# A change to a kernel

A Trainium2 kernel in Tile for eight cores. Each change is traced through the code before it is run; then its result is given, and at the end why.

## The inputs

From the reference program:

~~~python
D_MODEL = 1024
BATCH = 1
SEQ = 2048
DEPTH = 1
N_META = 16
HEAD_DIM = 64
N_HEADS = D_MODEL // HEAD_DIM
N_KV_HEADS = N_HEADS // 4
GQA_GROUP = N_HEADS // N_KV_HEADS
WINDOW = 128
ATTN_BLOCK = 128
ROPE_THETA = 500000.0
ROPE_DIM = HEAD_DIM // 4
ML_HEADS = 4
ML_V_DIM = D_MODEL // ML_HEADS
ML_QK_DIM = ML_V_DIM // 2
ML_CHUNK = 64
CONV_WIDTH = 4
RMS_EPS = 1e-6
LN_EPS = 1e-6
NEG_BIG = -1e30
ATTN_WIDTH = N_HEADS * HEAD_DIM
KV_WIDTH = N_KV_HEADS * HEAD_DIM
ML_QK_WIDTH = ML_HEADS * ML_QK_DIM
ML_WIDTH = ML_HEADS * ML_V_DIM
SPLIT_SIZES = (ATTN_WIDTH, KV_WIDTH, KV_WIDTH, ATTN_WIDTH,
               2 * ML_QK_WIDTH, ML_WIDTH, ML_HEADS, ML_HEADS, ML_WIDTH, ML_WIDTH,
               D_MODEL, D_MODEL)
IN_WIDTH = sum(SPLIT_SIZES)
SPLIT_POINTS = tuple(int(c) for c in np.cumsum(SPLIT_SIZES)[:-1])
kernel_name = "hybrid_swa_sink_mlstm_gated_merge"
_drawn_inputs = setup_float32
def setup_float32(seed: int = 0) -> dict:
    key = jax.random.key(0)
    ks = jax.random.split(key, 16)
    nrm = jax.random.normal
    x = nrm(ks[0], (BATCH, SEQ, D_MODEL), jnp.float32)
    meta_tokens = nrm(ks[1], (N_META, D_MODEL), jnp.float32)
    norm_pre = 1.0 + 0.01 * nrm(ks[2], (DEPTH, D_MODEL), jnp.float32)
    w_in = nrm(ks[3], (DEPTH, D_MODEL, IN_WIDTH), jnp.float32) * D_MODEL ** -0.5
    attn_sinks = 0.5 * nrm(ks[4], (DEPTH, N_HEADS), jnp.float32)
    conv_w = nrm(ks[5], (DEPTH, CONV_WIDTH, 2 * ML_QK_WIDTH), jnp.float32) * CONV_WIDTH ** -0.5
    conv_b = 0.01 * nrm(ks[6], (DEPTH, 2 * ML_QK_WIDTH), jnp.float32)
    i_bias = 0.1 * nrm(ks[7], (DEPTH, ML_HEADS), jnp.float32)
    f_bias = 3.0 + 3.0 * jax.random.uniform(ks[8], (DEPTH, ML_HEADS), jnp.float32)
    mlstm_gate_bias = jnp.concatenate([i_bias, f_bias], axis=-1)
    mlstm_head_norm = 1.0 + 0.01 * nrm(ks[9], (DEPTH, ML_WIDTH), jnp.float32)
    w_attn_out = nrm(ks[10], (DEPTH, ATTN_WIDTH, D_MODEL), jnp.float32) * ATTN_WIDTH ** -0.5
    w_mlstm_out = nrm(ks[11], (DEPTH, ML_WIDTH, D_MODEL), jnp.float32) * ML_WIDTH ** -0.5
    w_out = nrm(ks[12], (DEPTH, D_MODEL, D_MODEL), jnp.float32) * D_MODEL ** -0.5
    norm_post = 1.0 + 0.01 * nrm(ks[13], (DEPTH, D_MODEL), jnp.float32)
    return {"x": x, "meta_tokens": meta_tokens, "norm_pre": norm_pre, "w_in": w_in,
            "attn_sinks": attn_sinks, "conv_w": conv_w, "conv_b": conv_b,
            "mlstm_gate_bias": mlstm_gate_bias, "mlstm_head_norm": mlstm_head_norm,
            "w_attn_out": w_attn_out, "w_mlstm_out": w_mlstm_out, "w_out": w_out,
            "norm_post": norm_post}
def setup_float32(seed=0):
    import zlib
    import numpy as np
    out = dict(_drawn_inputs(seed))
    spreads = {}
    factors = {'norm_pre': 3.849,
     'attn_sinks': 64.0,
     'conv_b': 64.0,
     'mlstm_head_norm': 51.111,
     'norm_post': 43.069}
    for name, (base, spread) in spreads.items():
        noise = np.random.default_rng([zlib.crc32(name.encode()), seed]).standard_normal(out[name].shape)
        drawn = base * np.exp(spread * noise) if base else spread * noise
        out[name] = __import__('jax').numpy.asarray(drawn.astype(out[name].dtype))
    for name, factor in factors.items():
        out[name] = (out[name] * factor).astype(out[name].dtype)
    return out
def setup_inputs():
    return {k: jnp.asarray(v).astype(jnp.bfloat16) for k, v in setup_float32(0).items()}
~~~

## The kernel

This version passes the check below. Parts that the changes do not touch are left out, as marked.

~~~python
import contextlib
import numpy as np
import ml_dtypes
from concourse import bass, mybir
from concourse.libnrt import PhysicalAddress, get_dma_mask_from_physical, logical_to_physical_core_id
BF = mybir.dt.bfloat16
F32 = mybir.dt.float32
AF = mybir.ActivationFunctionType
ALU = mybir.AluOpType
AX = mybir.AxisListType
NPBF = ml_dtypes.bfloat16
D = 1024
NT = 400
M0, H0, O0 = 125, 141, 144
# ... lines 15 to 18 left out
GROUPS = [list(range(8))]
HV = 129
# ... lines 21 to 23 left out
WB = (272, 275)
def input_shard_spec():
    return {}
def _tables():
    inv = (500000.0 ** (-np.arange(0, 16, 2, dtype=np.float32) / np.float32(16))).astype(np.float32)
    pc = np.zeros((8, 128, 2 * NT + WB[0] + WB[1]), np.float32)
    pc[:, :, 0:NT] = 1.0
# ... lines 31 to 34 left out
    for c in range(8):
# ... lines 36 to 39 left out
        for h in range(2):
            for half in range(2):
                r = h * 64 + half * 8
                pc[c, r : r + 8, 0:NT] = np.cos(ang)
                pc[c, r : r + 8, NT : 2 * NT] = np.sin(ang)
# ... lines 45 to 47 left out
        pc[c, :, o : o + 125] = m0[:, 0:125]
        pc[c, :, o + 141 : o + 272] = m0[:, 125:256]
        o += WB[0]
        pc[c, :, o + 16 : o + 19] = NEG
        pc[c, :, o + 19 : o + 275] = m1
# ... lines 53 to 59 left out
    cf = np.concatenate([np.eye(128), trin], axis=1).astype(np.float32)
    sc = np.zeros((8, 128, 8), np.float32)
    for c in range(8):
        sc[c, :, 0] = 1.0 if c == 0 else 0.0
        sc[c, :, 1] = 0.0 if c == 0 else 1.0
        sc[c, :, 2 + c // 2] = 1.0
    sel4 = np.zeros((4, 4 * 128), np.float32)
    for h in range(4):
        sel4[h, h * 128 : (h + 1) * 128] = 1.0
    return pc, cb, cf, sc, sel4
def _route(arm, rank):
    phys = logical_to_physical_core_id(arm.logical - arm.logical % 8 + rank, arm.node_id_4)
    pa = PhysicalAddress.from_phys(phys, node_id=arm.node_id_4)
    return pa, get_dma_mask_from_physical(arm.pa.phys, phys)
def kernel(tc, ins, outs):
    nc = tc.nc
    V, S, G, T = nc.vector, nc.scalar, nc.gpsimd, nc.tensor
    out = outs[0]
    x = ins["x"]
    w_in = ins["w_in"]
    meta = ins["meta_tokens"]
    pc_np, cb_np, cf_np, sc_np, sel4_np = _tables()
    t_pc = nc.inline_tensor(pc_np.astype(NPBF), name="t_pc")
    t_cb = nc.inline_tensor(cb_np.astype(NPBF), name="t_cb")
    t_cf = nc.inline_tensor(cf_np, name="t_cf")
    t_sc = nc.inline_tensor(sc_np, name="t_sc")
    t_sel4 = nc.inline_tensor(sel4_np, name="t_sel4")
    pid = nc.sync.partition_id()
    with contextlib.ExitStack() as st:
        cst = st.enter_context(tc.tile_pool(name="cst", bufs=1))
        act = st.enter_context(tc.tile_pool(name="act", bufs=1))
# ... lines 91 to 131 stand in the diff
        nc.sync.dma_start(
# ... lines 133 to 141 stand in the diff
        gpost = cst.tile([128, D], BF, name="gpost")
        wz = wk.tile([128, 512], BF, name="wz", tag="junk")
        V.memset(wz[:], 0.0)
# ... lines 145 to 158 stand in the diff
        gpre, ghead, cvb, cvw = prm[:, 0:8], prm[:, 8:16], prm[:, 16:24], prm[:, 24:56]
        uT = act.tile([128, 8, NT], BF, name="uT")
        def norm_tile(xt, n, col, on_act):
            ss = wk.tile([128, 1], F32, name="ss")
            junk = wk.tile([128, D], BF, name="junk", tag="junk")
            if on_act:
                S.activation(junk[:n], xt[:n], AF.Square, accum_out=ss[:n])
# ... lines 166 to 173 stand in the diff
            for k in range(8):
                T.transpose(pt[:, k, 0:n], xs[:n, k * 128 : (k + 1) * 128], idb[0:n, 0:n])
            return pt
        def put_uT(pt, n, col):
# ... lines 178 to 189 stand in the diff
        cvqb = cst.tile([128, 4], F32, name="cvqb")
        V.tensor_scalar(cvqb[:], prm[:, 16:20], SQ, None, ALU.mult)
        cvqw = cst.tile([128, 4, 4], F32, name="cvqw")
        V.tensor_scalar(cvqw[:], prm[:, 24:56].rearrange("p (i a) -> p i a", a=8)[:, :, 0:4], SQ, None, ALU.mult)
        gbf = cst.tile([36, 1], F32, name="gbf")
        V.tensor_copy(gbf[:], gb[:])
        hb = wk.tile([128, 8, 3], F32, name="hb")
        V.tensor_scalar(hb[:], uT[:, :, H0:O0], sc[:, 1:2], None, ALU.mult)
        V.scalar_tensor_tensor(uT[:, :, H0:O0], uT[:, :, H0 - 3 : H0], sc[:, 0:1], hb[:], ALU.mult, ALU.add)
        def projT(ps, w, lsl, c0, n):
            for k in range(8):
                T.matmul(ps, w[:, k, lsl], uT[:, k, c0 : c0 + n], start=(k == 0), stop=(k == 7))
        def projN(ps, t0, tn, w, csl):
            for k in range(8):
                T.matmul(ps, uT[:, k, t0 : t0 + tn], w[:, k, csl], start=(k == 0), stop=(k == 7))
        vx = act.tile([128, 2, 4, 2, 130], BF, name="vx")
        V.memset(vx[:, :, :, :, 128:130], 1.0)
        wg = cst.tile([128, 8, 36], BF, name="wg36")
# ... lines 208 to 210 left out
        def put_v(ci, w):
            for ti in range(2):
                ps = pmm.tile([128, 512], F32, name="ps", tag="mm")
                projN(ps[:], O0 + 128 * ti, 128, w, slice(0, 512))
                S.copy(
                    vx[:, ti, 2 * ci : 2 * ci + 2, :, 0:128], ps[:].rearrange("p (h u v) -> p h u v", h=2, u=2)
                )
        psg = pmm.tile([36, NK], F32, name="psg", tag="mm")
        projT(psg[:], wg, slice(0, 36), M0, NK)
# ... lines 220 to 222 left out
        for h in range(4):
            ps = pmm.tile([128, 512], F32, name="ps", tag="mm")
            projT(ps[:, 0:NK], wmk, slice(h * 128, (h + 1) * 128), M0, NK)
            S.copy(rawk[:, h, 3:278], ps[:, 0:NK])
# ... lines 227 to 229 left out
        psm = pmm.tile([128, 512], F32, name="ps", tag="mm")
        projN(psm[0:16, 0:128], M0, 16, wmvs, slice(0, 128))
        S.copy(vms[:, 0:128], psm[0:16, 0:128])
        rows = act.tile([4, 5, NK], F32, name="rows", tag="gB")
        li, fr, fa, lf, arow = (rows[:, i, :] for i in range(5))
        V.tensor_scalar(li, psg[0:4], gbf[0:4], None, ALU.add)
        V.tensor_scalar(fr, psg[32:36], gbf[32:36], None, ALU.add)
        V.scalar_tensor_tensor(fa, fr, -1.0, fr, ALU.mult, ALU.max)
        S.activation(fa, fa, AF.Exp, scale=-1.0)
        S.activation(fa, fa, AF.Ln, bias=1.0)
# ... lines 240 to 242 left out
        onesr = cst.tile([4, 256], F32, name="onesr")
        V.memset(onesr[:], 1.0)
        brow = act.tile([4, NK], F32, name="brow")
        crow = act.tile([4, NK], F32, name="crow")
        for c0, n in ((0, 16), (19, 256)):
            sl = slice(c0, c0 + n)
            V.tensor_tensor_scan(brow[:, sl], onesr[:, 0:n], lf[:, sl], 0.0, ALU.mult, ALU.add)
            V.tensor_tensor(arow[:, sl], li[:, sl], brow[:, sl], ALU.subtract)
            V.tensor_tensor_scan(crow[:, sl], arow[:, sl], arow[:, sl], -3.0e38, ALU.max, ALU.max)
# ... lines 252 to 258 stand in the diff
        V.tensor_copy(cols[:, 0:2, :], pcol[:, 0:2, :])
        V.tensor_copy(cols[0:16, 2, :], pcol[0:16, 2, :])
        dg = act.tile([4, 16], F32, name="dg")
        V.tensor_scalar(dg[:, 0:4], idf[0:4, 0:4], crow[:, 274:275], None, ALU.mult)
# ... lines 263 to 269 stand in the diff
        wst = act.tile([128, 3, 4], F32, name="wst")
        for ti in range(2):
            V.tensor_tensor(wst[:, ti, :], cols[:, ti, 0:4], AB[:, 0:4], ALU.subtract)
        V.tensor_tensor(wst[0:16, 2, :], cols[0:16, 2, 0:4], AB[0:16, 8:12], ALU.subtract)
        S.activation(wst[:, 0:2, :], wst[:, 0:2, :], AF.Exp)
        S.activation(wst[0:16, 2, :], wst[0:16, 2, :], AF.Exp)
        V.tensor_tensor(wst[0:16, 2, :], wst[0:16, 2, :], sc[0:16, 2:6], ALU.mult)
        m0a = act.tile([128, 4], F32, name="m0a")
        V.tensor_tensor(m0a[:], AB[:, 8:12], AB[:, 12:16], ALU.add)
        V.tensor_tensor(m0a[:], m0a[:], sc[:, 2:6], ALU.mult)
        Mc = act.tile([128, 9], F32, name="Mc")
        V.tensor_reduce(Mc[:, 0:1], m0a[:], AX.X, ALU.add)
        kT = act.tile([128, 4, NK], BF, name="kT")
        cw = cvw.rearrange("p (i a) -> p i a", a=8)
        for h in range(4):
            acc = wk.tile([128, NK], F32, name="acc", tag="acc")
            acc2 = wk.tile([128, NK], F32, name="acc2", tag="acc2")
            G.tensor_scalar(
                acc[:], rawk[:, h, 0:275], cw[:, 0, 4 + h : 5 + h], cvb[:, 4 + h : 5 + h], ALU.mult, ALU.add
            )
            V.scalar_tensor_tensor(acc2[:], rawk[:, h, 1:276], cw[:, 1, 4 + h : 5 + h], acc[:], ALU.mult, ALU.add)
            V.scalar_tensor_tensor(acc[:], rawk[:, h, 2:277], cw[:, 2, 4 + h : 5 + h], acc2[:], ALU.mult, ALU.add)
            V.scalar_tensor_tensor(acc2[:], rawk[:, h, 3:278], cw[:, 3, 4 + h : 5 + h], acc[:], ALU.mult, ALU.add)
            th = wk.tile([128, NK], F32, name="th", tag="th")
            S.activation(th[:], acc2[:], AF.Tanh, scale=0.5)
            V.scalar_tensor_tensor(kT[:, h, :], th[:], 1.0, acc2[:], ALU.add, ALU.mult)
        kw = act.tile([128, 3, 4, 128], BF, name="kw", tag="kw")
        for ti, (c0, n) in enumerate(((19, 128), (147, 128), (0, 16))):
            pk = ptp.tile([128, 4, 128], BF, name="pk", tag="tp")
            for h in range(4):
                T.transpose(pk[:n, h, :], kT[:, h, c0 : c0 + n], idb)
            V.tensor_tensor(
                kw[:n, ti], pk[:n], wst[:n, ti, :].unsqueeze(2).to_broadcast([n, 4, 128]), ALU.mult
            )
        pay = act.tile([128, 8, P1], BF, name="pay", tag="pay")
# ... lines 305 to 317 stand in the diff
        S.copy(Cs[:, 0, :], pmt[:])
        got = act.tile([128, 8, P1], BF, name="got")
        with tc.collective(replica_groups=GROUPS, shared_outs=[got[:]], sems=1) as cc:
            (recv,) = cc.sems
            inc = cc.remote_dma_broadcast_einops(got[:], pay[:], remote_sem=recv, rearrange="R P S F -> S P R F")
            cc.wait_inc(recv, inc, acquire=[got[:]])
        wkv = load_w(w_in, C_AK, 512, "wkv")
        nc.sync.dma_start(out=pcb[:], in_=t_pc[bass.ds(pid, 1), :, :].rearrange("a p f -> (a p) f"))
        kr = act.tile([128, 4, NT], BF, name="kr")
        def rope(dsts, src, cs, ncol):
            pr = pmm.tile([128, 512], F32, name="pr", tag="mm")
            T.matmul(pr[:, 0:ncol], rot, src, start=True, stop=True)
            tmp = wk.tile([128, NT], BF, name="rtmp", tag="rtmp")
            V.tensor_tensor(tmp[:, 0:ncol], pr[:, 0:ncol], sinb[:, cs : cs + ncol], ALU.mult)
            tmc = wk.tile([128, NT], BF, name="rtmc", tag="rtmc")
            G.tensor_tensor(tmc[:, 0:ncol], src, cosb[:, cs : cs + ncol], ALU.mult)
            for dst, rs_ in dsts:
                V.tensor_tensor(dst, tmc[rs_, 0:ncol], tmp[rs_, 0:ncol], ALU.add)
        lo, hi = slice(0, 64), slice(64, 128)
        for g2 in range(2):
            ps = pmm.tile([128, 512], F32, name="ps", tag="mm")
            projT(ps[:, 0:NT], wkv, slice(g2 * 128, (g2 + 1) * 128), 0, NT)
            ks = wk.tile([128, NT], BF, name="ks", tag="ks")
            S.copy(ks[:], ps[:, 0:NT])
            ge, go = 2 * g2, 2 * g2 + 1
# ... lines 343 to 354 stand in the diff
        for hd in range(4):
            i = hd % 2
            S.copy(
                vaB[32 * hd : 32 * hd + 19, :, hd // 2, i * 64 : i * 64 + 64],
                psM[0:19, 0:256].rearrange("p (g d) -> p g d", g=4),
            )
        wq = [load_w(w_in, C_AQ + 512 * i, 512, f"wq{i}") for i in range(2)]
        qr = act.tile([128, 8, 256], BF, name="qr", tag="gA")
        for ct in range(8):
            ps = pmm.tile([128, 512], F32, name="ps", tag="mm")
            projT(ps[:, 0:256], wq[ct // 4], slice((ct % 4) * 128, (ct % 4 + 1) * 128), O0, 256)
            qs = wk.tile([128, 256], BF, name="qs", tag="qs")
            S.copy(qs[:], ps[:, 0:256])
            rope([(qr[:, ct, :], slice(0, 128))], qs[:], O0, 256)
        azs = act.tile([128, 8, 256], BF, name="azs", tag="gB")
        def silu2(dst, ps, n):
            th = wk.tile([128, 256], BF, name="thz", tag="thz")
            S.activation(th[:, 0:n], ps, AF.Tanh, scale=0.5)
            V.scalar_tensor_tensor(dst, th[:, 0:n], 1.0, ps, ALU.add, ALU.mult)
        waz = [load_w(w_in, C_AZ + 512 * i, 512, f"waz{i}") for i in range(2)]
        for ct in range(8):
            ps = pmm.tile([128, 512], F32, name="ps", tag="mm")
            projT(ps[:, 0:256], waz[ct // 4], slice((ct % 4) * 128, (ct % 4 + 1) * 128), O0, 256)
            silu2(azs[:, ct, :], ps[:, 0:256], 256)
        gotf = got[:].rearrange("p r f -> p (r f)").bitcast(F32).rearrange("p (r f) -> p r f", r=8)
        gA, gB = gotf[:, :, 65], gotf[:, :, 66]
        V.tensor_tensor_scan(Mc[:, 1:9], gA, gB, Mc[:, 0:1], ALU.max, ALU.add)
# ... lines 382 to 386 left out
        S.activation(w12[:], w12[:], AF.Exp)
# ... lines 388 to 391 left out
        for j in range(7):
            G.tensor_scalar(Cs[:, j + 1, :], got[:, j, 0:HV], w12[:, 1, j : j + 1], None, ALU.mult)
            V.scalar_tensor_tensor(
                Cs[:, j + 1, :], Cs[:, j, :], w12[:, 0, j : j + 1], Cs[:, j + 1, :], ALU.mult, ALU.add
            )
        S.copy(snd[:, :, 0:HV], Cs[:])
        cin = act.tile([128, 8, P2], BF, name="cin")
        with tc.collective(replica_groups=GROUPS, shared_outs=[cin[:]], sems=1) as cc:
            (recv,) = cc.sems
            inc = cc.remote_dma_broadcast_einops(cin[:], snd[:], remote_sem=recv, rearrange="R P S F -> S P R F")
            cc.wait_inc(recv, inc, acquire=[cin[:]])
        cinf = cin[:].rearrange("p r f -> p (r f)").bitcast(F32).rearrange("p (h u f) -> p h u f", h=4, u=2)
        atz = act.tile([128, 8, 256], BF, name="atz")
# ... lines 405 to 477 stand in the diff
            ps = pmm.tile([128, 512], F32, name="ps", tag="mm")
            projT(ps[:, 0:259], wmq, slice(h * 128, (h + 1) * 128), H0, 259)
            rq = wk.tile([128, 259], BF, name="rq", tag="ks")
            S.copy(rq[:], ps[:, 0:259])
            a1 = wk.tile([128, 256], F32, name="a1", tag="acc")
            a2 = wk.tile([128, 256], F32, name="a2", tag="acc2")
            G.tensor_scalar(a1[:], rq[:, 0:256], cvqw[:, 0, h : h + 1], cvqb[:, h : h + 1], ALU.mult, ALU.add)
            V.scalar_tensor_tensor(a2[:], rq[:, 1:257], cvqw[:, 1, h : h + 1], a1[:], ALU.mult, ALU.add)
            V.scalar_tensor_tensor(a1[:], rq[:, 2:258], cvqw[:, 2, h : h + 1], a2[:], ALU.mult, ALU.add)
            V.scalar_tensor_tensor(a2[:], rq[:, 3:259], cvqw[:, 3, h : h + 1], a1[:], ALU.mult, ALU.add)
            th = wk.tile([128, NK], F32, name="th", tag="th")
            S.activation(th[:, 0:256], a2[:], AF.Tanh, scale=0.5 / SQ)
            V.scalar_tensor_tensor(qT[:, h, :], th[:, 0:256], 1.0, a2[:], ALU.add, ALU.mult)
        def gate(c0, name):
            tg = act.tile([128, 2, D], BF, name=name)
            for ci in range(2):
                w = load_w(w_in, c0 + 512 * ci, 512, f"w_{name}{ci}")
                for t in range(2):
                    ps = pmm.tile([128, 512], F32, name="ps", tag="mm")
                    projN(ps[:], O0 + 128 * t, 128, w, slice(0, 512))
                    S.activation(tg[:, t, ci * 512 : (ci + 1) * 512], ps[:], AF.Tanh, scale=0.5)
            return tg
        to = gate(C_MO, "to")
        mzs = act.tile([128, 8, 256], BF, name="mzs")
        wmz = [load_w(w_in, C_MZ + 512 * i, 512, f"wmz{i}") for i in range(2)]
        for ct in range(8):
            ps = pmm.tile([128, 512], F32, name="ps", tag="mm")
            projT(ps[:, 0:256], wmz[ct // 4], slice((ct % 4) * 128, (ct % 4 + 1) * 128), O0, 256)
            silu2(mzs[:, ct, :], ps[:, 0:256], 256)
            G.tensor_scalar(mzs[:, ct, :], mzs[:, ct, :], ghead[:, ct : ct + 1], None, ALU.mult)
        tga = gate(C_GA, "tga")
        tgm = gate(C_GM, "tgm")
        m_in = cinf[:, :, 0, 65]
        fl = act.tile([128, 2, 4], F32, name="fl")
        V.tensor_tensor(fl[:], cols[:, 0:2, 64:68], m_in.unsqueeze(1).to_broadcast([128, 2, 4]), ALU.max)
        V.tensor_tensor(fl[:], fl[:], cols[:, 0:2, 32:36], ALU.add)
        V.tensor_scalar(fl[:], fl[:], -1.0, 80.0, ALU.mult, ALU.min)
        S.activation(fl[:], fl[:], AF.Exp)
# ... lines 516 to 522 stand in the diff
            wi = wk.tile([128, 256], BF, name="wi", tag="qs")
            S.activation(wi[:], g0[:, h, :], AF.Exp, bias=mi, scale=-1.0)
            V.tensor_tensor(qw[:, h, :], qT[:, h, :], wi[:], ALU.mult)
        hmz = act.tile([128, 8, 256], BF, name="hmz")
        d8 = act.tile([128, 2, 4], F32, name="d8")
        mv = act.tile([128, 2, 4, 2], F32, name="mv")
        for t in range(2):
            ts_ = slice(t * 128, (t + 1) * 128)
            z4 = act.tile([128, 4, 256], BF, name=f"z4{t}", tag=("pay", "raw")[t])
            for h in range(4):
                sT = []
                for s_ in range(t + 1):
                    a_s = cols[:, s_, h : h + 1]
                    ga_ = wk.tile([128, 128], F32, name="ga_", tag="ga")
                    if s_ == t:
                        V.scalar_tensor_tensor(ga_[:], g0[:, h, ts_], a_s, trin, ALU.max, ALU.add)
                    else:
# ... lines 540 to 553 stand in the diff
                pn2 = pn[:].rearrange("p (u v) -> p u v", u=2)
                S.activation(d8[:, t, h : h + 1], pn[:, 128:129], AF.Abs)
                V.scalar_tensor_tensor(
                    z4[:, h, :].rearrange("p (u v) -> p u v", u=2),
                    to[:, t, h * 256 : (h + 1) * 256].rearrange("p (u v) -> p u v", u=2),
                    1.0, pn2[:, :, 0:128], ALU.add, ALU.mult,
                )
# ... lines 561 to 565 left out
            V.reciprocal(r[:], d8[:, t])
# ... lines 567 to 569 left out
            V.tensor_scalar(vr[:], vr[:], 4e-6, None, ALU.add)
            rs4 = wk.tile([128, 4], F32, name="rs4", tag="rs4")
            G.tensor_tensor(rs4[:], vr[:], mhalf[:, 0:4], ALU.pow)
            V.tensor_tensor(rs4[:], rs4[:], r[:], ALU.mult)
            hn = wk.tile([128, D], BF, name="hn", tag="xs")
# ... lines 575 to 579 left out
            ph = ptp.tile([128, 8, 128], BF, name="ph", tag="tp")
            for ct in range(8):
                T.transpose(ph[:, ct, :], hn[:, ct * 128 : (ct + 1) * 128], idb)
            V.tensor_tensor(hmz[:, :, ts_], ph[:], mzs[:, :, ts_], ALU.mult)
        nc.sync.dma_start(out=gpost[:], in_=ins["norm_post"][0, :].partition_broadcast(128))
        m1 = act.tile([128, 2, D], BF, name="m1", tag="gB")
        def ynat(src, w, t):
            ps = pmm.tile([128, 512], F32, name="ps", tag="mm")
            for k in range(8):
                T.matmul(ps[:], src[:, k, t * 128 : (t + 1) * 128], w[:, k, :], start=(k == 0), stop=(k == 7))
            return ps
        for half in range(2):
            w = load_w(ins["w_attn_out"], 512 * half, 512, f"wao{half}")
            for t in range(2):
                ps = ynat(atz, w, t)
                hs = slice(half * 512, (half + 1) * 512)
                V.scalar_tensor_tensor(m1[:, t, hs], tga[:, t, hs], 1.0, ps[:], ALU.add, ALU.mult)
# ... lines 597 to 606 stand in the diff
                hs = slice(half * 512, (half + 1) * 512)
                ps = ynat(hmz, wym[half], t)
                tm = wk.tile([128, 512], BF, name="tm", tag="tm")
                V.scalar_tensor_tensor(tm[:], tgm[:, t, hs], 1.0, ps[:], ALU.add, ALU.mult)
                V.tensor_tensor(tm[:], tm[:], m1[:, t, hs], ALU.add)
# ... lines 612 to 659 stand in the diff
~~~

## The check

Each version is built for the chip and then run in the instruction-level simulator with its race detector on. The run must end, and the outputs must be finite and agree with the reference within bounds. A version can fail by a data race, a semaphore race, a deadlock, NaN or inf, wrong values, a read of memory that it has not written, or a refusal by the build. The simulator fills memory that was never written with NaN and refuses most reads of bytes that still belong to an earlier tile. Tile gives a tile its slot at its first write; tiles of one tag take their slots in the order in which the code first writes them, while other ready work may be reordered; a deadlock over slots is found when the kernel is built.

## Change 1, to the kernel above

~~~diff
--- before.py
+++ after.py
@@ -91,41 +91,42 @@
         big = st.enter_context(tc.tile_pool(name="big", bufs=1))
         wp = st.enter_context(tc.tile_pool(name="wp", bufs=5))
         wk = st.enter_context(tc.tile_pool(name="wk", bufs=2))
-        pmm = st.enter_context(tc.tile_pool(name="pmm", bufs=3, space=bass.MemoryType.PSUM))
-        pat = st.enter_context(tc.tile_pool(name="pat", bufs=3, space=bass.MemoryType.PSUM))
+        pmm = st.enter_context(tc.tile_pool(name="pmm", bufs=2, space=bass.MemoryType.PSUM))
+        pS = st.enter_context(tc.tile_pool(name="pS", bufs=2, space=bass.MemoryType.PSUM))
+        pO = st.enter_context(tc.tile_pool(name="pO", bufs=2, space=bass.MemoryType.PSUM))
         ptp = st.enter_context(tc.tile_pool(name="ptp", bufs=2, space=bass.MemoryType.PSUM))
         xo = [act.tile([128, D], BF, name=f"xo{t}") for t in range(2)]
-        xh = act.tile([128, D], BF, name="xh", tag="ot0")
-        xm = act.tile([16, D], BF, name="xm", tag="ot1")
+        xh = act.tile([128, D], BF, name="xh", tag="xh")
+        xm = act.tile([16, D], BF, name="xm", tag="xm")
         pb = ((pid * 2 + 15) % 16) * 128
         cb = cst.tile([128, 256], BF, name="cb")
         idb, rot = cb[:, 0:128], cb[:, 128:256]
         cf = cst.tile([128, 256], F32, name="cf")
         idf, trin = cf[:, 0:128], cf[:, 128:256]
         sc = cst.tile([128, 8], F32, name="sc")
+        par = cst.tile([56, 128], BF, name="par")
+        gb = cst.tile([36, 1], BF, name="gb")
+        V.memset(gb[:], 0.0)
         nc.sync.dma_start(out=xo[0][:], in_=x[0, bass.ds(pid * 256, 128), :])
         nc.sync.dma_start(out=xo[1][:], in_=x[0, bass.ds(pid * 256 + 128, 128), :])
         nc.scalar.dma_start(out=cb[:], in_=t_cb[:, :])
+        G.dma_start(out=par[0:8, :], in_=ins["norm_pre"][0, :].rearrange("(a b) -> a b", b=128))
+        G.dma_start(out=par[24:56, :], in_=ins["conv_w"][0, :, :].rearrange("i (a b) -> (i a) b", b=128))
         nc.sync.dma_start(out=xh[0:125, :], in_=x[0, bass.ds(pb, 125), :])
         nc.scalar.dma_start(out=xh[125:128, :], in_=meta[0:3, :])
+        nc.scalar.dma_start(out=par[8:16, :], in_=ins["mlstm_head_norm"][0, :].rearrange("(a b) -> a b", b=128))
         nc.sync.dma_start(out=xm[13:16, :], in_=x[0, bass.ds(pb + 125, 3), :])
         nc.scalar.dma_start(out=xm[0:13, :], in_=meta[3:16, :])
-        par = cst.tile([56, 128], BF, name="par")
-        G.dma_start(out=par[0:8, :], in_=ins["norm_pre"][0, :].rearrange("(a b) -> a b", b=128))
-        G.dma_start(out=par[8:16, :], in_=ins["mlstm_head_norm"][0, :].rearrange("(a b) -> a b", b=128))
-        G.dma_start(out=par[16:24, :], in_=ins["conv_b"][0, :].rearrange("(a b) -> a b", b=128))
-        G.dma_start(out=par[24:56, :], in_=ins["conv_w"][0, :, :].rearrange("i (a b) -> (i a) b", b=128))
-        gb = cst.tile([36, 1], BF, name="gb")
-        V.memset(gb[:], 0.0)
-        G.dma_start(out=gb[0:4, :], in_=ins["mlstm_gate_bias"][0, 0:4].unsqueeze(1))
-        G.dma_start(out=gb[32:36, :], in_=ins["mlstm_gate_bias"][0, 4:8].unsqueeze(1))
-        G.dma_start(out=cf[:], in_=t_cf[:, :])
+        nc.scalar.dma_start(out=par[16:24, :], in_=ins["conv_b"][0, :].rearrange("(a b) -> a b", b=128))
+        nc.scalar.dma_start(out=gb[0:4, :], in_=ins["mlstm_gate_bias"][0, 0:4].unsqueeze(1))
+        nc.scalar.dma_start(out=gb[32:36, :], in_=ins["mlstm_gate_bias"][0, 4:8].unsqueeze(1))
+        nc.sync.dma_start(out=sc[:], in_=t_sc[bass.ds(pid, 1), :, :].rearrange("a p f -> (a p) f"))
         def load_w(src, c0, n, name):
             w = wp.tile([128, 8, n], BF, name=name, tag="w")
             nc.sync.dma_start(out=w[:], in_=src[0, :, c0 : c0 + n].rearrange("(k p) c -> p k c", p=128))
             return w
         wmv1 = load_w(w_in, C_MV + 512, 520, "wmv1")
-        nc.sync.dma_start(out=sc[:], in_=t_sc[bass.ds(pid, 1), :, :].rearrange("a p f -> (a p) f"))
+        nc.scalar.dma_start(out=cf[:], in_=t_cf[:, :])
         wmk = load_w(w_in, C_MK, 512, "wmk")
         wmv0 = load_w(w_in, C_MV, 512, "wmv0")
         wmvs = act.tile([128, 8, 128], BF, name="wmvs", tag="gA")
@@ -133,9 +134,9 @@
             out=wmvs[:], in_=w_in[0, :, bass.ds(C_MV + pid * 128, 128)].rearrange("(k p) c -> p k c", p=128)
         )
         sel4 = cst.tile([4, 512], F32, name="sel4")
-        G.dma_start(out=sel4[:], in_=t_sel4[:, :])
+        nc.scalar.dma_start(out=sel4[:], in_=t_sel4[:, :])
         sink = cst.tile([128, 16], BF, name="sink")
-        G.dma_start(out=sink[:], in_=ins["attn_sinks"][0, :].partition_broadcast(128))
+        nc.scalar.dma_start(out=sink[:], in_=ins["attn_sinks"][0, :].partition_broadcast(128))
         pcb = cst.tile([128, 2 * NT + WB[0] + WB[1]], BF, name="pcb")
         cosb, sinb = pcb[:, 0:NT], pcb[:, NT : 2 * NT]
         masks = (pcb[:, 2 * NT : 2 * NT + WB[0]], pcb[:, 2 * NT + WB[0] :])
@@ -145,14 +146,12 @@
         onec = cst.tile([128, 1], F32, name="onec")
         V.memset(onec[:], 1.0)
         lnw = wk.tile([128, 1], F32, name="lnw", tag="rs")
-        S.activation(lnw[:], onec[:], AF.Ln)
+        S.activation(lnw[:], onec[:], AF.Exp)
         pw = pmm.tile([128, 512], F32, name="pw", tag="mm")
         for _ in range(9):
             T.matmul(pw[:], wz[:, 0:128], wz[:], start=True, stop=True)
         mhalf = cst.tile([128, 4], F32, name="mhalf")
         V.memset(mhalf[:], -0.5)
-        epsr = cst.tile([128, 1], F32, name="epsr")
-        V.memset(epsr[:], 1e-6)
         ones_c = cst.tile([4, 128], F32, name="ones_c")
         V.memset(ones_c[:], 1.0)
         prm = cst.tile([128, 56], F32, name="prm")
@@ -166,8 +165,8 @@
             else:
                 V.scalar_tensor_tensor(junk[:n], xt[:n], 1.0, xt[:n], ALU.mult, ALU.mult, accum_out=ss[:n])
             rs = wk.tile([128, 1], F32, name="rs")
-            S.activation(rs[:n], ss[:n], AF.Ln, bias=epsr[:n], scale=1.0 / D)
-            S.activation(rs[:n], rs[:n], AF.Exp, scale=-0.5)
+            V.tensor_scalar(ss[:n], ss[:n], 1.0 / D, 1e-6, ALU.mult, ALU.add)
+            G.tensor_tensor(rs[:n], ss[:n], mhalf[:n, 0:1], ALU.pow)
             xs = wk.tile([128, D], BF, name="xs", tag="xs")
             V.tensor_scalar(xs[:n], xt[:n], rs[:n], None, ALU.mult)
             pt = ptp.tile([128, 8, 128], BF, name="pt", tag="tp")
@@ -178,12 +177,12 @@
             V.tensor_tensor(
                 uT[:, :, col : col + n], pt[:, :, 0:n], gpre.unsqueeze(2).to_broadcast([128, 8, n]), ALU.mult
             )
-        pt0 = norm_tile(xo[0], 128, O0, True)
-        pp = pat.tile([128, 56], BF, name="pp", tag="at")
+        pt0 = norm_tile(xo[0], 128, O0, False)
+        pp = pO.tile([128, 56], BF, name="pp", tag="o")
         T.transpose(pp[:], par[:], idb[0:56, 0:56])
         V.tensor_copy(prm[:], pp[:])
         put_uT(pt0, 128, O0)
-        put_uT(norm_tile(xo[1], 128, O0 + 128, False), 128, O0 + 128)
+        put_uT(norm_tile(xo[1], 128, O0 + 128, True), 128, O0 + 128)
         put_uT(norm_tile(xh, 128, 0, True), 128, 0)
         put_uT(norm_tile(xm, 16, 128, True), 16, 128)
         SQ = 0.25 * 128.0**-0.5
@@ -252,7 +251,7 @@
             V.tensor_copy(R3[0:4, sl], arow[:, sl])
             V.tensor_copy(R3[32:36, sl], brow[:, sl])
             V.tensor_copy(R3[64:68, sl], crow[:, sl])
-        pcol = pat.tile([128, 3, 68], F32, name="pcol", tag="at")
+        pcol = pO.tile([128, 3, 68], F32, name="pcol", tag="o")
         for ti, (t0, tn) in enumerate(((19, 128), (147, 128), (0, 16))):
             T.transpose(pcol[:tn, ti, :], R3[:, t0 : t0 + tn], idf[0:68, 0:68])
         cols = act.tile([128, 3, 68], F32, name="cols")
@@ -263,7 +262,7 @@
         V.tensor_scalar(dg[:, 4:8], idf[0:4, 0:4], brow[:, 274:275], None, ALU.mult)
         V.tensor_scalar(dg[:, 8:12], idf[0:4, 0:4], crow[:, 15:16], 0.0, ALU.mult, ALU.max)
         V.tensor_scalar(dg[:, 12:16], idf[0:4, 0:4], brow[:, 15:16], None, ALU.mult)
-        pab = pat.tile([128, 16], F32, name="pab", tag="at")
+        pab = pO.tile([128, 16], F32, name="pab", tag="o")
         T.matmul(pab[:], ones_c[:], dg[:], start=True, stop=True)
         AB = act.tile([128, 16], F32, name="AB")
         V.tensor_copy(AB[:], pab[:])
@@ -305,13 +304,13 @@
         payf = pay[:].rearrange("p r f -> p (r f)").bitcast(F32).rearrange("p (h u f) -> p h u f", h=4, u=2)
         V.memset(payf[:, :, :, 64:65], 0.0)
         for h in range(4):
-            pc = pat.tile([128, 2 * HV], F32, name="pc", tag="at")
+            pc = pO.tile([128, 2 * HV], F32, name="pc", tag="o")
             for ti in range(2):
                 T.matmul(pc[:], kw[:, ti, h, :], vx[:, ti, h, :, 0:HV], start=(ti == 0), stop=(ti == 1))
             S.copy(pay[:, 2 * h : 2 * h + 2, 0:HV], pc[:].rearrange("p (u v) -> p u v", u=2))
         for u in range(2):
             V.tensor_copy(payf[:, :, u, 65:67], AB[:, 0:8].rearrange("p (a h) -> p h a", a=2))
-        pmt = pat.tile([128, HV], F32, name="pmt", tag="at")
+        pmt = pO.tile([128, HV], F32, name="pmt", tag="o")
         for h in range(4):
             T.matmul(pmt[:], kw[0:16, 2, h, :], vms[:, 0:HV], start=(h == 0), stop=(h == 3))
         Cs = act.tile([128, 8, HV], F32, name="Cs", tag="Cs")
@@ -343,12 +342,12 @@
             rope([(kr[lo, ge, :], lo), (kr[hi, go, :], hi)], ks[:], 0, NT)
             V.tensor_copy(kr[hi, ge, :], kr[lo, ge, :])
             V.tensor_copy(kr[lo, go, :], kr[hi, go, :])
-        va = act.tile([128, 3, 256], BF, name="va")
+        va = act.tile([128, 3, 256], BF, name="va", tag="xm")
         for ti, (t0, tn) in enumerate(((0, 125), (O0, 128), (O0 + 128, 128))):
             ps = pmm.tile([128, 512], F32, name="ps", tag="mm")
             projN(ps[:tn, 0:256], t0, tn, wkv, slice(256, 512))
             S.copy(va[:tn, ti, :], ps[:tn, 0:256])
-        vaB = act.tile([128, 4, 2, 128], BF, name="vaB")
+        vaB = act.tile([128, 4, 2, 128], BF, name="vaB", tag="xh")
         G.memset(vaB[:], 0.0)
         psM = pmm.tile([128, 512], F32, name="ps", tag="mm")
         projN(psM[0:19, 0:256], M0, 19, wkv, slice(256, 512))
@@ -405,73 +404,81 @@
         pMs = [act.tile([128, 4, 32], BF, name=f"pM{i}") for i in range(2)]
         for i in range(2):
             V.memset(pMs[i][:], 0.0)
-        for b in range(2):
+        def att_scores(b, g):
             W = WB[b]
             k0 = 0 if b == 0 else M0
             bs = slice(b * 128, (b + 1) * 128)
+            sm = wk.tile([128, 4, 276], F32, name="sm", tag="sm")
+            mx = wk.tile([128, 4], F32, name="mx", tag="mx")
+            for hd in range(4):
+                ct = 2 * g + hd // 2
+                hs_ = slice((hd % 2) * 64, (hd % 2) * 64 + 64)
+                pss = pS.tile([128, 275], F32, name="pss", tag="s")
+                T.matmul(pss[:, 0:W], qr[hs_, ct, bs], kr[hs_, g, k0 : k0 + W], start=True, stop=True)
+                V.tensor_tensor_reduce(
+                    sm[:, hd, 0:W], pss[:, 0:W], masks[b], 1.0, -3.0e38, ALU.add, ALU.max, mx[:, hd : hd + 1]
+                )
+            nm = wk.tile([128, 4], F32, name="nm", tag="nm")
+            sk = sink[:, 4 * g : 4 * g + 4]
+            V.scalar_tensor_tensor(nm[:], mx[:], 0.125, sk, ALU.mult, ALU.max)
+            V.tensor_scalar(nm[:], nm[:], -1.0, None, ALU.mult)
+            es = wk.tile([128, 4], F32, name="es", tag="es")
+            V.tensor_tensor(es[:], sk, nm[:], ALU.add)
+            return sm, nm, es
+        def att_rest(b, g, sm, nm, es):
+            W = WB[b]
+            bs = slice(b * 128, (b + 1) * 128)
             chunks = ((125, 0, 0), (128, 144, 1)) if b == 0 else ((128, 19, 1), (128, 147, 2))
             mo = 125 if b == 0 else 0
-            for g in range(4):
-                sm = wk.tile([128, 4, 276], F32, name="sm", tag="sm")
-                mx = wk.tile([128, 4], F32, name="mx", tag="mx")
+            den = wk.tile([128, 4], F32, name="den", tag="den")
+            p = wk.tile([128, 4, 276], BF, name="p", tag="p")
+            S.activation(es[:], es[:], AF.Exp)
+            for hd in range(4):
+                S.activation(
+                    p[:, hd, 0:W], sm[:, hd, 0:W], AF.Exp, bias=nm[:, hd : hd + 1], scale=0.125,
+                    accum_out=den[:, hd : hd + 1],
+                )
+            V.tensor_tensor(den[:], den[:], es[:], ALU.add)
+            rd = wk.tile([128, 4], F32, name="rd", tag="rd")
+            V.reciprocal(rd[:], den[:])
+            pM = pMs[g % 2]
+            V.tensor_tensor(
+                pM[:, :, 0:19], p[:, :, mo : mo + 19], rd[:].unsqueeze(2).to_broadcast([128, 4, 19]), ALU.mult
+            )
+            for hd in range(4):
+                V.tensor_scalar(p[:, hd, 0:W], p[:, hd, 0:W], rd[:, hd : hd + 1], None, ALU.mult)
+            pT = wk.tile([128, 9, 128], BF, name="pT", tag="pT")
+            for kt, (n, c0, _) in enumerate(chunks):
+                pl = ptp.tile([128, 8, 128], BF, name="pl", tag="tp")
+                j = 0
+                if kt == 0:
+                    T.transpose(pl[:, 0, :], pM[:].rearrange("p h m -> p (h m)"), idb)
+                    j = 1
                 for hd in range(4):
-                    ct = 2 * g + hd // 2
-                    hs_ = slice((hd % 2) * 64, (hd % 2) * 64 + 64)
-                    pss = pat.tile([128, 275], F32, name="pss", tag="at")
+                    T.transpose(pl[:, j + hd, :], p[:, hd, c0 : c0 + 128], idb)
+                if kt == 0:
+                    V.tensor_copy(pT[:, 0:5], pl[:, 0:5])
+                else:
+                    S.copy(pT[:, 5:9], pl[:, 0:4])
+            po = pO.tile([128, 2, 128], F32, name="po", tag="o")
+            vs = slice(g * 64, g * 64 + 64)
+            for kt, (n, _, tv) in enumerate(chunks):
+                for i in range(2):
                     T.matmul(
-                        pss[:, 0:W], qr[hs_, ct, bs], kr[hs_, g, k0 : k0 + W], start=True, stop=True
+                        po[i * 64 : i * 64 + 64], va[0:n, tv, vs], pT[0:n, 1 + 4 * kt + i : 5 + 4 * kt : 2, :],
+                        start=(kt == 0), stop=(kt == 1),
                     )
-                    V.tensor_tensor_reduce(
-                        sm[:, hd, 0:W], pss[:, 0:W], masks[b], 1.0, -3.0e38, ALU.add, ALU.max, mx[:, hd : hd + 1]
-                    )
-                nm = wk.tile([128, 4], F32, name="nm", tag="nm")
-                sk = sink[:, 4 * g : 4 * g + 4]
-                V.scalar_tensor_tensor(nm[:], mx[:], 0.125, sk, ALU.mult, ALU.max)
-                V.tensor_scalar(nm[:], nm[:], -1.0, None, ALU.mult)
-                es = wk.tile([128, 4], F32, name="es", tag="es")
-                V.tensor_tensor(es[:], sk, nm[:], ALU.add)
-                S.activation(es[:], es[:], AF.Exp)
-                den = wk.tile([128, 4], F32, name="den", tag="den")
-                p = wk.tile([128, 4, 276], BF, name="p", tag="p")
-                for hd in range(4):
-                    S.activation(
-                        p[:, hd, 0:W], sm[:, hd, 0:W], AF.Exp, bias=nm[:, hd : hd + 1], scale=0.125,
-                        accum_out=den[:, hd : hd + 1],
-                    )
-                V.tensor_tensor(den[:], den[:], es[:], ALU.add)
-                rd = wk.tile([128, 4], F32, name="rd", tag="rd")
-                V.reciprocal(rd[:], den[:])
-                pM = pMs[g % 2]
-                V.tensor_tensor(
-                    pM[:, :, 0:19], p[:, :, mo : mo + 19], rd[:].unsqueeze(2).to_broadcast([128, 4, 19]), ALU.mult
-                )
-                for hd in range(4):
-                    V.tensor_scalar(p[:, hd, 0:W], p[:, hd, 0:W], rd[:, hd : hd + 1], None, ALU.mult)
-                pT = wk.tile([128, 2, 4, 128], BF, name="pT", tag="pT")
-                pl = ptp.tile([128, 2, 4, 128], BF, name="pl", tag="tp")
-                pm_ = pat.tile([128, 128], BF, name="pm_", tag="at")
-                T.transpose(pm_[:], pM[:].rearrange("p h m -> p (h m)"), idb)
-                pMT = wk.tile([128, 128], BF, name="pMT", tag="pMT")
-                V.tensor_copy(pMT[:], pm_[:])
-                for kt, (n, c0, _) in enumerate(chunks):
-                    for hd in range(4):
-                        T.transpose(pl[0:n, kt, hd, :], p[:, hd, c0 : c0 + n], idb)
-                    if kt == 0:
-                        V.tensor_copy(pT[0:n, kt], pl[0:n, kt])
-                    else:
-                        S.copy(pT[0:n, kt], pl[0:n, kt])
-                po = pat.tile([128, 2, 128], F32, name="po", tag="at")
-                vs = slice(g * 64, g * 64 + 64)
-                for kt, (n, _, tv) in enumerate(chunks):
-                    for i in range(2):
-                        T.matmul(
-                            po[i * 64 : i * 64 + 64], va[0:n, tv, vs], pT[0:n, kt, i:4:2, :],
-                            start=(kt == 0), stop=(kt == 1),
-                        )
-                    if kt == 0:
-                        for c in range(2):
-                            T.matmul(po[:, c, :], vaB[:, g, c, :], pMT[:], start=False, stop=False)
-                V.tensor_tensor(atz[:, 2 * g : 2 * g + 2, bs], po[:], azs[:, 2 * g : 2 * g + 2, bs], ALU.mult)
+                if kt == 0:
+                    for c in range(2):
+                        T.matmul(po[:, c, :], vaB[:, g, c, :], pT[:, 0, :], start=False, stop=False)
+            V.tensor_tensor(atz[:, 2 * g : 2 * g + 2, bs], po[:], azs[:, 2 * g : 2 * g + 2, bs], ALU.mult)
+        its = [(b, g) for b in range(2) for g in range(4)]
+        nxt = att_scores(*its[0])
+        for n_, it in enumerate(its):
+            cur = nxt
+            if n_ + 1 < len(its):
+                nxt = att_scores(*its[n_ + 1])
+            att_rest(*it, *cur)
         wmq = load_w(w_in, C_MQ, 512, "wmq")
         qT = act.tile([128, 4, 256], BF, name="qT")
         for h in range(4):
@@ -516,7 +523,7 @@
         g0 = act.tile([128, 4, 256], F32, name="g0", tag="gA")
         qw = act.tile([128, 4, 256], BF, name="qw", tag="kw")
         for h in range(4):
-            rb = pat.tile([128, 256], F32, name="rb", tag="at")
+            rb = pS.tile([128, 256], F32, name="rb", tag="s")
             T.matmul(rb[:], sel4[:, h * 128 : (h + 1) * 128], crow[:, 19:275], start=True, stop=True)
             mi = m_in[:, h : h + 1]
             V.tensor_scalar(g0[:, h, :], rb[:], mi, None, ALU.max)
@@ -540,14 +547,14 @@
                         V.tensor_scalar(ga_[:], g0[:, h, ts_], a_s, None, ALU.max)
                     dT = wk.tile([128, 128], BF, name="dT", tag="dT")
                     S.activation(dT[:], ga_[:], AF.Exp, bias=a_s, scale=-1.0)
-                    pq = pat.tile([128, 128], F32, name="pq", tag="at")
+                    pq = pS.tile([128, 128], F32, name="pq", tag="s")
                     T.matmul(
                         pq[:], kT[:, h, 19 + 128 * s_ : 147 + 128 * s_], qT[:, h, ts_], start=True, stop=True
                     )
                     sm_ = wk.tile([128, 128], BF, name=f"sT{s_}", tag=f"sT{s_}")
                     V.tensor_tensor(sm_[:], pq[:], dT[:], ALU.mult)
                     sT.append(sm_)
-                pn = pat.tile([128, 2 * HV], F32, name="pn", tag="at")
+                pn = pO.tile([128, 2 * HV], F32, name="pn", tag="o")
                 T.matmul(pn[:], qw[:, h, ts_], cin[:, 2 * h : 2 * h + 2, 0:HV], start=True, stop=False)
                 for s_ in range(t + 1):
                     T.matmul(pn[:], sT[s_][:], vx[:, s_, h, :, 0:HV], start=False, stop=(s_ == t))
@@ -597,10 +604,13 @@
         wym = [load_w(ins["w_mlstm_out"], 512 * i, 512, f"wym{i}") for i in range(2)]
         wo = [load_w(ins["w_out"], 512 * i, 512, f"wout{i}") for i in range(2)]
         mgT = act.tile([128, 8, 256], BF, name="mgT", tag="Cs")
-        allo = [big.tile([128, 7, D], BF, name=f"allo{t}") for t in range(2)]
-        for t in range(2):
-            G.memset(allo[t][:], 0.0)
-        def finish_tile(t):
+        allo = [big.tile([128, 7, n], BF, name=f"allo{i}") for i, n in enumerate((D, 512, 512))]
+        for i, n in enumerate((D, 512, 512)):
+            for r in range(7):
+                G.tensor_copy(
+                    allo[i][:, r, :].bitcast(F32), cin[:, 0, 0:2].bitcast(F32).to_broadcast([128, n // 2])
+                )
+        def finish_mm(t):
             ts_ = slice(t * 128, (t + 1) * 128)
             pg = ptp.tile([128, 8, 128], BF, name="pg", tag="tp")
             for half in range(2):
@@ -612,48 +622,60 @@
                 for c in range(4):
                     T.transpose(pg[:, half * 4 + c, :], tm[:, c * 128 : (c + 1) * 128], idb)
                 S.copy(mgT[:, half * 4 : half * 4 + 4, ts_], pg[:, half * 4 : half * 4 + 4, :])
+            return [ynat(mgT, wo[half], t) for half in range(2)]
+        def finish_norm(t, pys):
             ssp = wk.tile([128, 2], F32, name="ssp", tag="ssp")
-            pys = []
+            ygs = []
             for half in range(2):
-                py = ynat(mgT, wo[half], t)
+                hs = slice(half * 512, (half + 1) * 512)
                 jk = wk.tile([128, 512], BF, name="jk", tag="junk")
-                S.activation(jk[:], py[:], AF.Square, accum_out=ssp[:, half : half + 1])
-                pys.append(py)
+                S.activation(jk[:], pys[half][:], AF.Square, accum_out=ssp[:, half : half + 1])
+                yg = wk.tile([128, 512], F32, name="yg", tag="xs")
+                V.tensor_tensor(yg[:], pys[half][:], gpost[:, hs], ALU.mult)
+                ygs.append(yg)
             s1 = wk.tile([128, 1], F32, name="s1", tag="s1")
             V.tensor_tensor(s1[:], ssp[:, 0:1], ssp[:, 1:2], ALU.add)
             V.tensor_scalar(s1[:], s1[:], 1.0 / D, 16e-6, ALU.mult, ALU.add)
             rp = wk.tile([128, 1], F32, name="rp", tag="rp")
             G.tensor_tensor(rp[:], s1[:], mhalf[:, 0:1], ALU.pow)
-            ot = act.tile([128, D], BF, name=f"ot{t}", tag=f"ot{t}")
-            yg0 = wk.tile([128, 512], F32, name="yg0", tag="xs")
-            yg1 = wk.tile([128, 512], F32, name="yg1", tag="pT")
-            S.activation(yg1[:], pys[1][:], AF.Copy, scale=rp[:])
-            V.scalar_tensor_tensor(yg0[:], pys[0][:], rp[:], gpost[:, 0:512], ALU.mult, ALU.mult)
-            V.tensor_tensor(ot[:, 0:512], yg0[:], xo[t][:, 0:512], ALU.add)
-            V.tensor_tensor(yg1[:], yg1[:], gpost[:, 512:1024], ALU.mult)
-            V.tensor_tensor(ot[:, 512:1024], yg1[:], xo[t][:, 512:1024], ALU.add)
-            return ot
+            ots = [act.tile([128, 512], BF, name=f"ot{t}{half}", tag=f"ot{t}{half}") for half in range(2)]
+            ya = wk.tile([128, 512], BF, name="ya", tag="tm")
+            S.activation(ya[:], ygs[1][:], AF.Copy, scale=rp[:])
+            V.scalar_tensor_tensor(ots[0][:], ygs[0][:], rp[:], xo[t][:, 0:512], ALU.mult, ALU.add)
+            V.tensor_tensor(ots[1][:], ya[:], xo[t][:, 512:1024], ALU.add)
+            return ots
         outv = out[0].rearrange("(r t p) f -> t p r f", r=8, t=2, p=128)
-        ots = [finish_tile(t) for t in range(2)]
-        with tc.collective(replica_groups=GROUPS, shared_outs=[a[:] for a in allo], sems=2) as cc:
-            for arm in tc.SwitchCoreId([mybir.EngineType.Pool], n=128):
-                rank = arm.logical % 8
-                if rank:
-                    pa, mask = _route(arm, 0)
-                    for t in range(2):
-                        cc.remote_dma(
-                            allo[t][:, rank - 1, :], ots[t][:], remote_sem=cc.sems[t],
-                            pid=pa.pnc, routing_id=pa.rid, dma_engine_mask=mask,
-                        )
-                else:
-                    cc.wait_entry_barrier(synchronizes=[a[:] for a in allo])
-                    total = 0
-                    base = arm.logical
-                    for r in range(1, 8):
-                        phys = logical_to_physical_core_id(base + r, arm.node_id_4)
-                        total += bin(get_dma_mask_from_physical(phys, arm.pa.phys)).count("1")
-                    for t in range(2):
-                        cc.wait_inc(cc.sems[t], total, acquire=[allo[t][:]])
-        for t in range(2):
-            nc.sync.dma_start(out=outv[t, :, 0, :], in_=ots[t][:])
-            nc.sync.dma_start(out=outv[t, :, 1:8, :], in_=allo[t][:])
+        pys0 = finish_mm(0)
+        ot0 = finish_norm(0, pys0)
+        pys1 = finish_mm(1)
+        with tc.collective(replica_groups=GROUPS, shared_outs=[a[:] for a in allo], sems=3) as cc:
+            def send(parts):
+                for arm in tc.SwitchCoreId([mybir.EngineType.Pool], n=128):
+                    rank = arm.logical % 8
+                    if rank:
+                        pa, mask = _route(arm, 0)
+                        for i, cs, ot in parts:
+                            cc.remote_dma(
+                                allo[i][:, rank - 1, cs], ot[:], remote_sem=cc.sems[i],
+                                pid=pa.pnc, routing_id=pa.rid, dma_engine_mask=mask,
+                            )
+                    else:
+                        cc.wait_entry_barrier(synchronizes=[allo[i][:] for i in sorted({i for i, _, _ in parts})])
+                        for i in sorted({i for i, _, _ in parts}):
+                            total = 0
+                            for r in range(1, 8):
+                                phys = logical_to_physical_core_id(arm.logical + r, arm.node_id_4)
+                                total += bin(get_dma_mask_from_physical(phys, arm.pa.phys)).count("1")
+                            total *= sum(1 for j, _, _ in parts if j == i)
+                            cc.wait_inc(cc.sems[i], total, acquire=[allo[i][:]])
+            c0, c1 = slice(0, 512), slice(512, 1024)
+            send([(0, c0, ot0[0]), (0, c1, ot0[1])])
+            for half in range(2):
+                nc.sync.dma_start(out=outv[0, :, 0, half * 512 : half * 512 + 512], in_=ot0[half][:])
+            nc.sync.dma_start(out=outv[0, :, 1:8, :], in_=allo[0][:])
+            ot1 = finish_norm(1, pys1)
+            send([(1, c0, ot1[0]), (2, c0, ot1[1])])
+            for half in range(2):
+                cs = slice(half * 512, half * 512 + 512)
+                nc.scalar.dma_start(out=outv[1, :, 0, cs], in_=ot1[half][:])
+                nc.sync.dma_start(out=outv[1, :, 1:8, cs], in_=allo[1 + half][:])
~~~

### Trace

1. Hunks in order.
- Pools: `pmm` 3→2 slots; `pat` (3) becomes `pS` (2) and `pO` (2). `xh`, `xm` get their own tags; small DMAs change queue.
- `sel4`, `sink` loads move to the ScalarE queue.
- The warm-up `Ln` becomes `Exp`; `epsr` is removed.
- `norm_tile`: `rs` now comes from `V.tensor_scalar` and `G.tensor_tensor(... ALU.pow)`.
- `pp`, `pcol`, `pab`, `pc`, `pmt`, `po`, `pn` move to tag "o"; `pss`, `rb`, `pq` to tag "s".
- `va` takes tag "xm", `vaB` tag "xh".
- Attention splits into `att_scores` and `att_rest`, one trip ahead; `pT` is `[128, 9, 128]`; transposes read `p[:, hd, c0 : c0 + 128]`.
- Tail: three `allo` tiles filled from `cin`; `finish_mm` and `finish_norm`; one collective with three semaphores and two `send` calls.

2. PSUM space. Each slot is one bank. Before: 3+3+2 = 8. After: 2+2+2+2 = 8. `pl` `[128, 8, 128]` bf16 is 2048 bytes, one bank; `pss` is 1100 bytes, `pn` 1032. It fits.

3. DMA queues. Does a moved DMA cast? The inputs are bf16 and `par`, `gb`, `sink` are BF; `cf` and `sel4` are F32 from float32 tables. No cast lands on the ScalarE queue. `V.memset(gb[:], 0.0)` still precedes both `gb` DMAs in the code. `epsr` had one user in the diff, which is removed with it.

4. `rs`. `mhalf` is written by `V.memset(mhalf[:], -0.5)` before the first `norm_tile`. (ss/D + 1e-6)^-0.5 equals exp(-0.5·ln(ss/D + 1e-6)). All GpSimd operands are in SBUF, with `n` = 128 or 16 from partition 0.

5. Can `pmm` with two slots deadlock early? `psg` takes slot A after `pw` and is read by `V.tensor_scalar(li, psg[0:4], ...)` and the `fr` line. Even while `psg` holds slot A, the four `ps` of the k projection, the `put_v` tiles and `psm` can cycle through slot B, each freed by its `S.copy`. The readers of `psg` need only `psg` and `gbf`, so no cycle forms. In `rope`, `ps` is freed by `S.copy(ks[:], ...)` before `pr` is needed. Lines 208 to 229 are partly left out and are not judged.

6. Tags "xm" and "xh" have one slot. `xm` and `xh` are last read in `norm_tile`; `va` and `vaB` are first written after the first collective. `vaB` gets `G.memset(vaB[:], 0.0)`. `va[125:128, 0]` stays unwritten, but the matmul reads `va[0:n, tv, vs]` with n = 125 for tv = 0.

7. The pipeline. `sm`, `nm`, `es` come from `wk` with two slots. Live at once are `cur` and `nxt`, two tiles per tag. The scores of trip n+2 need the slot of trip n, whose `att_rest` stands earlier in the code. `pss` is freed by its `tensor_tensor_reduce`.

8. Does the widened transpose read unwritten columns of `p`? `p` has 276 columns, written on `0:W`.
- b = 0, W = 272: kt = 0 reads 0:128, kt = 1 reads 144:272.
- b = 1, W = 275: reads 19:147 and 147:275.
All lie inside `0:W`. For b = 0, kt = 0 the extra rows 125:128 of `pT` are finite and are cut off by `pT[0:n]`.

9. `pT` indices. kt = 0 writes `pl[:, 0]` (from `pM`) and `pl[:, 1:5]`, copied to `pT[:, 0:5]`; kt = 1 writes `pl[:, 0:4]` of a fresh tile, copied to `pT[:, 5:9]`. Reads: kt = 0, i = 0 gives 1:5:2 = 1, 3 (heads 0, 2); i = 1 gives 2, 4 (heads 1, 3); kt = 1 gives 5, 7 and 6, 8. This matches the old `i:4:2`. `pT[:, 0, :]` replaces `pMT`. The `start` flags on `po` are unchanged: the two `start=True` matmuls cover partitions 0:64 and 64:128, different quadrants, which the Trainium skill's page "PSUM — Partial Sum Buffer" states are independent.

10. Tail slots. In `finish_mm(0)` two `ynat(hmz...)` tiles are freed by their VectorE reads, then `pys0` holds both "mm" slots. `finish_norm(0)` frees them by `S.activation(jk...)` and `V.tensor_tensor(yg...)`, which need only `gpost` and slots of "xs", "junk" and "ssp". Both `yg` (2048 bytes) fit the two "xs" slots. `finish_mm(1)` then proceeds. `pys1` holds both banks into the collective, where no other "mm" tile is made. `ya` shares "tm", whose earlier tiles are freed by their transposes.

11. Tail arithmetic. Half 0: (py·gpost)·rp + x; half 1: `ya` = bf16((py·gpost)·rp), plus x. One extra bf16 rounding on half the columns, of the size of the output's own. ScalarE and VectorE both read `pys[half]`; Tile serializes two engines on one bank of a tile.

12. The fill of `allo` reads `cin[:, 0, 0:2]` as one F32. These columns lie in `0:HV`, which `S.copy(snd[:, :, 0:HV], Cs[:])` writes and the second collective delivers. Two finite bf16 values form a finite fp32, since the high half gives the exponent. On rank 0 all seven rows are overwritten remotely. The copies stand before the collective, and `wait_entry_barrier` names the tiles. Space: 14336 + 2·7168 = 28672 bytes, as 2·14336 before.

13. Semaphore counts. First `send`: both parts have i = 0, so each of seven senders posts two DMAs on `cc.sems[0]` and `total` is doubled. The single `wait_inc` asks for the full sum, so only all fourteen DMAs can meet it. Second `send`: sems 1 and 2 each get one DMA per sender, `total` times 1. Shapes: `allo[1][:, rank-1, 0:512]` and `allo[2][:, rank-1, 0:512]` against `[128, 512]`; the stores `outv[1, :, 1:8, cs]` match `[128, 7, 512]`.

14. The structure of the collective is new. `cc.wait_entry_barrier` is now called twice in one collective, the second time for `allo[1]`, `allo[2]`. `finish_norm(1, pys1)` runs VectorE, ScalarE and GpSimd work inside the block, and stores of `allo[0]` and `ot0` are issued between two `SwitchCoreId` arms. Is the store of `allo[0]` ordered after the remote writes? On rank 0 `wait_inc(..., acquire=[allo[i][:]])` precedes it in code. On ranks 1 to 7 nothing writes `allo[0]` remotely and the store reads the fill. Whether the builder accepts a second entry barrier, or carries the acquire out of the arm before the block ends, the Trainium skill does not say, and the printed lines do not decide it.

15. Weighing. No printed line shows a certain fault: banks total 8, slots close in steps 5, 7 and 10, every new read has a writer, and the counts match. The open risk is step 14, where a refusal, a hang or a race could come from the builder's handling. The riskiest new access is `nc.sync.dma_start(out=outv[0, :, 1:8, :], in_=allo[0][:])` inside the collective, closed by `cc.wait_inc(cc.sems[i], total, acquire=[allo[i][:]])` with the doubled total. The forecast is a pass, with moderate confidence.

Verdict before the run: it passes the check (chance of passing: 52 in 100).

### Result

The version passed the check.

## Why change 1 passed

A near version read memory that it had not written, or went out of bounds:

~~~text
concourse.bass_interp.WorkerFailure: Worker process crashed during simulation: 4 (exit code 1), 7 (exit code 1)
Worker 4 raised RuntimeError: Attempt to read data for sbuf tensor allo0_1976 (id: 311) accessed memory that's uninitialized
(The other workers' errors are in this exception's `raised`, and on stderr.)
~~~

From that version to this one:

~~~diff
--- before.py
+++ after.py
@@ -606,4 +606,9 @@
         mgT = act.tile([128, 8, 256], BF, name="mgT", tag="Cs")
         allo = [big.tile([128, 7, n], BF, name=f"allo{i}") for i, n in enumerate((D, 512, 512))]
+        for i, n in enumerate((D, 512, 512)):
+            for r in range(7):
+                G.tensor_copy(
+                    allo[i][:, r, :].bitcast(F32), cin[:, 0, 0:2].bitcast(F32).to_broadcast([128, n // 2])
+                )
         def finish_mm(t):
             ts_ = slice(t * 128, (t + 1) * 128)
~~~

The kernel ends with stores that every core runs: `nc.sync.dma_start(out=outv[0, :, 1:8, :], in_=allo[0][:])` and `in_=allo[1 + half][:]` stand outside the arms of `tc.SwitchCoreId`. The `cc.remote_dma` calls all use `_route(arm, 0)`, so only rank 0's `allo` tiles receive data. On ranks 1 to 7 the sole writer of those bytes is the added `G.tensor_copy(allo[i][:, r, :].bitcast(F32), cin[:, 0, 0:2]...)` loop. It covers 7 rows of each tile, with `n // 2` F32 words a row: 512 for `allo0`, 256 for the other two.

The deciding rule comes from the check and the message: a store's read of SBUF bytes that nothing has written is refused. The near version lacks the loop, and worker 4 reports `allo0_1976` as uninitialized; worker 7 crashed too. Both are non-zero ranks. The message names no instruction; the store of `allo[0][:]` is the only read of that tile in the printed code. The old kernel was protected by `G.memset(allo[t][:], 0.0)`, which the change removes.

On rank 0, `cc.wait_inc(..., acquire=[allo[i][:]])` executes nothing and only declares a count, doubled for `cc.sems[0]`. The store is a later read of the acquired tile and stands after the join of the arms, so it waits for the largest count over the arms, which is rank 0's. On the other ranks the join pads the count up to that value, which brings them no data. The version was not run on a chip, and the simulator pass does not speak for one.

The trace in hindsight. The forecast was right. Steps 12 and 14 decided it: the fill writes all of `allo`, and "On ranks 1 to 7 nothing writes `allo[0]` remotely and the store reads the fill". Step 15 named the store of `allo[0]` as the riskiest access, but only for its ordering on rank 0, and did not name the fill as the guard that the near version's run exposes. The result settles step 14's doubt for the builder and simulator: a second `cc.wait_entry_barrier` and stores inside the block are accepted. Step 5 rested partly on left-out lines and said so; step 12's claim that `cin[:, 0, 0:2]` is written needs the left-out shape of `snd`.

To carry over. When a gather buffer is filled remotely on one rank only but its store runs on all cores, check that a local write covers every byte of each new or reshaped tile on the other ranks before that store.
